# A change to a kernel

A Trainium2 kernel in raw Bass. Each change is traced through the code before it is run; then its result is given, and at the end why.

## The inputs

From the reference program:

~~~python
D_MODEL = 1024
BATCH = 1
SEQ = 1024
DEPTH = 1
DEC_BATCH = 8
DEC_SEQ = 4
PAST_LEN = 1024
PAGE_SIZE = 128
HEAD_DIM = 64
NSA_HEADS = 8
FOX_HEADS = 8
MIX_WIDTH = (NSA_HEADS + FOX_HEADS) * HEAD_DIM
NSA_KV_HEADS = 2
NSA_GROUP = NSA_HEADS // NSA_KV_HEADS
CMP_BLOCK = 32
CMP_STRIDE = 16
CMP_HIDDEN = 2 * HEAD_DIM
SLC_BLOCK = 64
N_SELECT = 16
WINDOW = 512
T5_BUCKETS = 32
T5_EXACT = T5_BUCKETS // 2
T5_MAX_DIST = 128
D_FF = -(-8 * D_MODEL // (3 * 256)) * 256
Q_BLOCK = 128
NORM_EPS = 1e-6
NEG_INF = -1e30
FORCE_SCORE = 1e4
FORGET_BIAS_INIT = 3.0
IN_SIZES = (NSA_HEADS * HEAD_DIM,) + (NSA_KV_HEADS * HEAD_DIM,) * 6 + (3 * NSA_HEADS,) + (FOX_HEADS * HEAD_DIM,) * 3 + (FOX_HEADS,)
IN_COLS = sum(IN_SIZES)
kernel_name = 'nsa_fox_hybrid_step'
_drawn_inputs = setup_inputs
def setup_inputs(seed: int = 0) -> dict:
    key = jax.random.key(seed)
    ks = jax.random.split(key, 32)
    def nrm(k, shape, scale=1.0):
        return scale * jax.random.normal(k, shape, jnp.float32)
    def gain(k, shape):
        return 1.0 + nrm(k, shape, 0.05)
    n_pages = PAST_LEN // PAGE_SIZE
    n_pool = (5 * DEC_BATCH * n_pages) // 4
    n_win = min(WINDOW, PAST_LEN)
    page_table = jax.random.permutation(ks[6], n_pool)[: DEC_BATCH * n_pages].reshape(DEC_BATCH, n_pages).astype(jnp.int32)
    return {
        'x_prompt': nrm(ks[0], (BATCH, SEQ, D_MODEL)),
        'x_sample': nrm(ks[1], (DEC_BATCH, DEC_SEQ, D_MODEL)),
        'cache_nsa_kv': nrm(ks[2], (DEPTH, n_pool, PAGE_SIZE, 4, NSA_KV_HEADS, HEAD_DIM)),
        'cache_fox_kv': nrm(ks[3], (DEPTH, n_pool, PAGE_SIZE, 2, FOX_HEADS, HEAD_DIM)),
        'cache_fox_logf': jax.nn.log_sigmoid(FORGET_BIAS_INIT + nrm(ks[4], (DEPTH, n_pool, PAGE_SIZE, FOX_HEADS))),
        'state_win_kv': nrm(ks[5], (DEPTH, DEC_BATCH, n_win, 2, NSA_KV_HEADS, HEAD_DIM)),
        'page_table': page_table,
        'rel_bias': nrm(ks[7], (T5_BUCKETS, NSA_HEADS), 0.5),
        'norm_mix_pre': gain(ks[8], (DEPTH, D_MODEL)),
        'norm_mix_post': gain(ks[9], (DEPTH, D_MODEL)),
        'norm_ffn_pre': gain(ks[10], (DEPTH, D_MODEL)),
        'norm_ffn_post': gain(ks[11], (DEPTH, D_MODEL)),
        'w_in': nrm(ks[12], (DEPTH, D_MODEL, IN_COLS), D_MODEL ** -0.5),
        'b_gate': nrm(ks[13], (DEPTH, 3, NSA_HEADS), 0.1),
        'b_forget': FORGET_BIAS_INIT + nrm(ks[14], (DEPTH, FOX_HEADS), 0.5),
        'cmp_pe': nrm(ks[15], (DEPTH, 2, CMP_BLOCK, HEAD_DIM), 0.1),
        'cmp_w1': nrm(ks[16], (DEPTH, 2, CMP_BLOCK * HEAD_DIM, CMP_HIDDEN), (CMP_BLOCK * HEAD_DIM) ** -0.5),
        'cmp_w2': nrm(ks[17], (DEPTH, 2, CMP_HIDDEN, HEAD_DIM), CMP_HIDDEN ** -0.5),
        'grp_norm_nsa': gain(ks[18], (DEPTH, NSA_HEADS * HEAD_DIM)),
        'grp_norm_fox': gain(ks[19], (DEPTH, FOX_HEADS * HEAD_DIM)),
        'w_o': nrm(ks[20], (DEPTH, MIX_WIDTH, D_MODEL), MIX_WIDTH ** -0.5),
        'w_ffn_gate': nrm(ks[21], (DEPTH, D_MODEL, D_FF), D_MODEL ** -0.5),
        'w_ffn_up': nrm(ks[22], (DEPTH, D_MODEL, D_FF), D_MODEL ** -0.5),
        'w_ffn_down': nrm(ks[23], (DEPTH, D_FF, D_MODEL), D_FF ** -0.5),
    }
def setup_inputs(seed=0):
    import zlib
    import numpy as np
    out = dict(_drawn_inputs(seed))
    spreads = {}
    factors = {}
    for name, (base, spread) in spreads.items():
        noise = np.random.default_rng([zlib.crc32(name.encode()), seed]).standard_normal(out[name].shape)
        drawn = base * np.exp(spread * noise) if base else spread * noise
        out[name] = jnp.asarray(drawn.astype(out[name].dtype))
    for name, factor in factors.items():
        out[name] = (out[name] * factor).astype(out[name].dtype)
    return out
~~~

## The kernel

This version passes the check below. Parts that the changes do not touch are left out, as marked.

~~~python
import numpy as np
import concourse.bass as bass
from concourse import mybir
from contextlib import ExitStack
F32 = mybir.dt.float32
F32R = mybir.dt.float32r
I32 = mybir.dt.int32
ACT = mybir.ActivationFunctionType
ALU = mybir.AluOpType
AX = mybir.AxisListType
P = 128
D = 1024
KD = D // P
T = 1024
QT = T // P
NS, TS = 8, 4
S = NS * TS
N = T + S
NB = N // 3
DH = 64
H = 8
G, R = 2, 4
PAST = 1024
PAGE = 128
PAGES = PAST // PAGE
WIN = 512
DFF = 2816
FT = DFF // P
CB, CS = 32, 16
NC = PAST // CS - 1
# ... lines 31 to 37 left out
    def __init__(self, sem, names, rounds=1):
        self.sem, self.names, self.per = sem, list(names), len(names)
# ... lines 40 to 48 left out
    def wait(self, eng, name, i=0, back=0):
        if back and not self.slack:
            return
        eng.wait_ge(self.sem, self.at(name, i, back))
# ... lines 53 to 65 left out
        l.update(n0=n, t0=t, stored0=list(stored))
# ... lines 67 to 73 left out
PLAN, NZ, NTURN, NAT_STORED = projection_plan()
TILE = {l["name"]: l["n0"] for l in PLAN}
def program(nc, a, o, c):
# ... lines 77 to 79 left out
    with root:
        def sb(ctx, name, shape, dt=F32):
            return ctx.enter_context(nc.sbuf_tensor(name, shape, dt))
        def sem(name):
            return root.enter_context(nc.semaphore(name))
        psum = root.enter_context(nc.psum_tensor("psum", [P, 8, 512], F32))
        bank = [psum[:, i, :] for i in range(8)]
        zT = nc.dram_tensor("zT", (NZ, P, N), F32).ap()
        vw_nat = nc.dram_tensor("vw_nat", (T, P), F32).ap()
        negck = nc.dram_tensor("negck", (H, T), F32).ap()
        gfT = nc.dram_tensor("gfT", (GF, N), F32).ap()
        bias_tab = nc.dram_tensor("bias_tab", (H, P, 384), F32).ap()
        gates_dram = nc.dram_tensor("gates_dram", (3, NS, H * TS), F32).ap()
        kc_dram = nc.dram_tensor("kc_dram", (G * DH, NC), F32).ap()
        vc_dram = nc.dram_tensor("vc_dram", (NC, G * DH), F32).ap()
        x_dram = nc.dram_tensor("x_dram", (P, KD, N), F32).ap()
        x1_dram = nc.dram_tensor("x1_dram", (P, KD, N), F32).ap()
        oT_dram = nc.dram_tensor("oT_dram", (2 * H * DH, N), F32).ap()
        ident = sb(root, "ident", [P, P])
        ones = sb(root, "ones", [P, P])
        gains = sb(root, "gains", [P, 6, KD])
        eps = sb(root, "eps", [P, 1])
        gf_nat = sb(root, "gf_nat", [P, QT + 1, GF])
# ... lines 103 to 108 stand in the diff
        build_a(nc, a, o, c, env)
        build_b(nc, a, o, c, env)
        with ExitStack() as ffn:
            with ExitStack() as later:
# ... lines 113 to 123 left out
def product(nc, dst, w_hi, w_lo, x_hi, x_lo, start, stop):
    nc.tensor.matmul(dst, w_hi, x_hi, start=start, stop=False)
    nc.tensor.matmul(dst, w_hi, x_lo, start=False, stop=False)
    return nc.tensor.matmul(dst, w_lo, x_hi, start=False, stop=stop)
TURN_BANKS = (0, 1, 2, 6, 7)
EARLY = KD * N + 2 * 2 * PAGES * 2 * P
def early_tiles(nc, ctx):
    w1 = ctx.enter_context(nc.sbuf_tensor("w1", [P, 2, CB, P], F32))
    ctx.enter_context(nc.sbuf_tensor("w1_rest", [P, KD * N - 2 * CB * P], F32))
    return w1, ctx.enter_context(nc.sbuf_tensor("chunks", [P, 2, 2, PAGES, 2 * P], F32))
def page_of(eng, pages, s, p):
    return eng.value_load(pages[0:1, s * PAGES + p:s * PAGES + p + 1], min_val=0, max_val=POOL_PAGES - 1)
def load_sequence(eng, a, pages, chunks, s, done):
    for p in range(PAGES):
        src = a["cache_nsa_kv"][0, bass.ds(page_of(eng, pages, s, p), 1)].rearrange("o p a g d -> (o p) (a g d)")[:, 0:2 * P]
        eng.dma_start(chunks[:, s // 2 % 2, s % 2, p, :], src).then_inc(done, 16)
def build_a(nc, a, o, c, env):
    (y_prompt, y_sample, nsa_kv_prompt, fox_kv_prompt, logf_prompt, win_kv_prompt,
     nsa_kv_sample, fox_kv_sample, logf_sample, win_kv_sample) = o
    ident, ones, gains, gf_nat, bank = (env[k] for k in ("ident", "ones", "gains", "gf_nat", "bank"))
    eps, pages, w1, chunks = (env[k] for k in ("eps", "pages", "w1", "chunks"))
    pages_loaded, w1_loaded, chunk_loaded = (env[k] for k in ("pages_loaded", "w1_loaded", "chunk_loaded"))
    x_dram, zT, vw_nat, negck, gfT = (env[k] for k in ("x_dram", "zT", "vw_nat", "negck", "gfT"))
    sem = env["sem"]
    ctx = ExitStack()
    with ctx:
        def sb(name, shape, dt=F32):
            return ctx.enter_context(nc.sbuf_tensor(name, shape, dt))
        xT = sb("xT", [P, KD, N])
        with ExitStack() as first:
            x_nat = first.enter_context(nc.sbuf_tensor("x_nat", [P, QT, D], F32))
            xs_nat = first.enter_context(nc.sbuf_tensor("xs_nat", [S, D], F32))
# ... lines 156 to 169 left out
        x_hi = sb("x_hi", [P, KD, N], F32R)
        x_lo = sb("x_lo", [P, KD, N], F32R)
# ... lines 172 to 174 left out
        w_hi = sb("w_hi", [P, 2, KD, P], F32R)
        w_lo = sb("w_lo", [P, 2, KD, P], F32R)
# ... lines 177 to 180 left out
        ones_set = sem("ones_set")
# ... lines 182 to 187 left out
        w_split = sem("w_split")
        gf_split = sem("gf_split")
        z_done = sem("z_done")
        z_copied = sem("z_copied")
# ... lines 192 to 222 left out
                def pair(i):
                    for s in range(2):
                        n = i * 2 + (l["n0"] + s)
                        sp.wait_ge(z_copied, n + 3)
                        sp.dma_start(zT[bass.ds(n, 1)].rearrange("o p n -> p (o n)"), z_stage[:, s, :]).then_inc(zt_stored[s], 16)
                    if not l["turn"]:
                        return
                    for s in range(2):
                        m = i * 2 + (l["t0"] + s)
                        sp.wait_ge(turn_copied, m * 3 + 5)
                        done = nat_stored[s]
                        if l["name"] == "win_kv":
                            kv = s
                            sp.dma_start(win_kv_prompt[0, 0].rearrange("(t p) a g d -> p t a (g d)", p=P)[:, :, kv],
                                           nat[:, s, QT // 2:QT, :]).then_inc(done, 16)
                            sp.dma_start(win_kv_sample[0, :, WIN - TS:WIN, kv].rearrange("s t g d -> s t (g d)"),
                                           nat[0:S, s, QT, :]).then_inc(done, 16)
                            if s == 1:
                                sp.dma_start(vw_nat.rearrange("(t p) d -> p t d", p=P), nat[:, s, 0:QT, :]).then_inc(done, 16)
                        else:
                            op, os = (nsa_kv_prompt, nsa_kv_sample) if l["name"] == "nsa_kv" else (fox_kv_prompt, fox_kv_sample)
                            cols = bass.ds(i * 256 + s * P, P)
                            sp.dma_start(op[0, 0].rearrange("(t p) a g d -> p t (a g d)", p=P)[:, :, cols],
                                           nat[:, s, 0:QT, :]).then_inc(done, 16)
                            sp.dma_start(os[0].rearrange("s t a g d -> (s t) (a g d)")[:, cols],
                                           nat[0:S, s, QT, :]).then_inc(done, 16)
# ... lines 249 to 276 left out
                def pair(i):
                    for s in range(2):
                        n = i * 2 + (l["n0"] + s)
                        pool.wait_ge(w_split, n + 1)
                        pool.dma_start(w_ring[:, s], W[:, :, bass.ds(i * 256 + (l["col"] + s * P), P)]).then_inc(w_loaded[s], 16)
# ... lines 282 to 287 left out
        def _(pe):
            pe.sem_inc(z_done, 2)
            pe.wait_ge(ident_loaded, 16)
            def turn_x(t):
                rows = P if t < QT else S
                pe.wait_ge(x_loaded[t // 2], 32 if t < QT else 16)
                for b in range(2):
                    j = 2 * t + b
                    if j >= 5:
                        pe.wait_ge(x_low, j - 4)
                        pe.wait_ge(x_raw, (j - 5) // 2 + 1)
                    for q in range(4):
                        k = 4 * b + q
                        src = x_nat[:, t, k * P:(k + 1) * P] if t < QT else xs_nat[:, k * P:(k + 1) * P]
                        last = nc.tensor.transpose(bank[TURN_BANKS[j % 5]][:, q * P:q * P + rows], src, ident[0:rows, 0:rows])
                    last.then_inc(xt_turned, 1)
            def gates(b):
                tok = slice(b * NB, (b + 1) * NB)
                pe.wait_ge(gf_split, 3)
                pe.wait_ge(x_low, 2 * (((b + 1) * NB - 1) // P) + 2)
# ... lines 308 to 311 left out
            def spread_rstd():
                pe.wait_ge(ones_set, 5)
                pe.wait_ge(inverted, 2)
                pe.wait_ge(x_raw, QT + 1)
                pe.wait_ge(x_low, 2 * QT + 2)
                for t in range(QT + 1):
                    n = P if t < QT else S
                    if t == QT:
                        pe.wait_ge(rstd_ready, 1)
# ... lines 321 to 348 stand in the diff
                        n = i * 2 + (l["n0"] + s)
                        m = i * 2 + (l["t0"] + s)
                        pe.wait_ge(z_copied, n + 3)
                        for part in range(3):
                            pe.wait_ge(turn_copied, m * 3 + (part + 1))
                            for q in range(4 if part < 2 else 1):
                                t = 4 * part + q
                                cols = P if part < 2 else S
                                dst = bank[6 + (part if s == 0 else 1 - part) % 2]
# ... lines 358 to 364 stand in the diff
                    pe.wait_ge(rstd_ready, 3)
                    for t in range(QT + 1):
                        n = P if t < QT else S
# ... lines 368 to 372 left out
        def _(act):
            def tile_of(j):
                t, b = divmod(j, 2)
                rows = P if t < QT else S
# ... lines 377 to 379 left out
            for t in range(QT + 1):
                rows = P if t < QT else S
                for b in range(2):
                    src, ks, tok = tile_of(2 * t + b)
# ... lines 384 to 392 stand in the diff
            act.wait_ge(squared, QT + 1)
            nc.scalar.activation(total[:, :], total[:, :], ACT.Sqrt, bias=eps[:, 0:1], scale=1.0 / D).then_inc(rooted, 1)
            for part in range(3):
                act.wait_ge(spread, part + 1)
                n = 4 * P if part < 2 else S
                nc.scalar.copy(rstd[:, part * 4 * P:part * 4 * P + n], bank[6 + part % 2][:, 0:n]).then_inc(rstd_ready, 1)
# ... lines 399 to 407 left out
            act.sem_inc(turn_copied, 2)
            for l in PLAN:
                if l["name"] == "q_f":
                    act.wait_ge(gf_stored, 80)
                    for kv in range(2):
                        for half in range(2):
                            act.dma_start(w1[half * DH:(half + 1) * DH, kv], a["cmp_w1"][0, kv].rearrange("(t d) n -> d t n", d=DH)).then_inc(w1_loaded, 16)
# ... lines 415 to 419 left out
                def pair(i):
                    for s in range(2):
                        m = i * 2 + (l["t0"] + s)
                        act.wait_ge(nat_stored[s], i * l["per"][s] + l["stored0"][s])
                        for part in range(3):
                            act.wait_ge(turned, m * 3 + (part + 1))
                            src = bank[6 + (part if s == 0 else 1 - part) % 2]
                            if part < 2:
                                nc.scalar.copy(nat[:, s, 4 * part:4 * part + 4, :],
                                               src[:, :].rearrange("p (q n) -> p q n", q=4)).then_inc(turn_copied, 1)
                            else:
                                nc.scalar.copy(nat[0:S, s, QT, :], src[0:S, 0:P]).then_inc(turn_copied, 1)
                loop(act, l["pairs"], pair)
# ... lines 433 to 438 stand in the diff
                ks, tok = slice(4 * b, 4 * b + 4), slice(t * P, t * P + rows)
                src = bank[TURN_BANKS[j % 5]].rearrange("p (q n) -> p q n", q=4)[:, :, 0:rows]
# ... lines 441 to 446 left out
                nc.vector.tensor_tensor(x_lo[:, ks, tok], src, x_hi[:, ks, tok].bitcast(F32), ALU.subtract).then_inc(x_low, 1)
            def split(n, s, load):
                dve.wait_ge(w_loaded[s], load)
                dve.wait_ge(z_done, n + 1)
                nc.vector.tensor_tensor(w_ring[:, s], w_ring[:, s], by_k.to_broadcast([P, KD, P]), ALU.mult).then_inc(w_high, 1)
                dve.wait_ge(w_high, n * 2 + 1)
                nc.vector.tensor_copy(w_hi[:, s], w_ring[:, s]).then_inc(w_high, 1)
                dve.wait_ge(w_high, n * 2 + 2)
                nc.vector.tensor_tensor(w_lo[:, s], w_ring[:, s], w_hi[:, s].bitcast(F32), ALU.subtract).then_inc(w_split, 1)
# ... lines 456 to 463 left out
            dve.wait_ge(gf_split, 2)
# ... lines 465 to 471 stand in the diff
                low(j)
# ... lines 473 to 480 left out
            for b in range(3):
                tok = slice(b * NB, (b + 1) * NB)
                nc.vector.tensor_tensor(gfz[:, tok], bank[3 + b][0:GF, 0:NB], rstd[0:GF, tok], ALU.mult).then_inc(gf_dve, 1)
            dve.wait_ge(gf_dve, 3)
            dve.sem_inc(z_copied, 1)
            dve.wait_ge(gf_act, 1)
            nc.vector.tensor_scalar(lf_min[:, :], gfz[0:H, :], 0.0, None, ALU.min).then_inc(gf_dve, 1)
# ... lines 488 to 491 left out
            nc.vector.tensor_tensor(gfz[0:H, :], lf_min[:, :], lf_abs[:, :], ALU.subtract).then_inc(gf_dve, 1)
# ... lines 493 to 495 left out
            for l in PLAN:
                scale = SCALE if l["name"] in ("q_n", "q_f") else 1.0
                def pair(i, ahead=True):
                    for s in range(2):
                        n = i * 2 + (l["n0"] + s)
                        dve.wait_ge(z_done, n + 3)
                        dve.wait_ge(zt_stored[s], i * 16 + 16 * (l["n0"] // 2 + 1))
                        for b in range(3):
                            tok = slice(b * NB, (b + 1) * NB)
                            last = nc.vector.scalar_tensor_tensor(out=z_stage[:, s, tok], in0=bank[3 * s + b][:, 0:NB], scalar=scale, in1=rstd[:, tok],
                                                                  op0=ALU.mult, op1=ALU.mult)
                        last.then_inc(z_copied, 1)
                        if ahead:
                            split(n + 2, s, i * 16 + 16 * (l["n0"] // 2 + 2))
# ... lines 510 to 518 left out
def loop(eng, count, body):
    if count == 1:
        body(0)
        return
    with eng.Fori(0, count) as i:
        body(i)
SEQ4 = 4
RN = NS // SEQ4
NEW = SEQ4 * TS
L = PAST + TS
LN = PAST + NEW
# ... lines 530 to 569 left out
        self.bank, self.before = {}, {}
# ... lines 571 to 641 left out
FILLS = [(kind, r, n) for r in range(RN) for kind in "KV" for n in range(PAGES)]
def build_b(nc, a, o, c, env):
    (y_prompt, y_sample, nsa_kv_prompt, fox_kv_prompt, logf_prompt, win_kv_prompt,
     nsa_kv_sample, fox_kv_sample, logf_sample, win_kv_sample) = o
    ident, psum, sem, pages, w1, chunks = (env[k] for k in ("ident", "psum", "sem", "pages", "w1", "chunks"))
    pages_loaded, w1_loaded, chunk_loaded = (env[k] for k in ("pages_loaded", "w1_loaded", "chunk_loaded"))
    zT, gfT, oT_dram, bias_tab, kc_dram, vc_dram, gates_dram = (env[k] for k in ("zT", "gfT", "oT_dram", "bias_tab", "kc_dram", "vc_dram", "gates_dram"))
    ctx = ExitStack()
    with ctx:
        def sb(name, shape, dt=F32, where=None):
            return (where or ctx).enter_context(nc.sbuf_tensor(name, shape, dt))
        with ExitStack() as early:
# ... lines 654 to 677 stand in the diff
        lfT = sb("lfT", [32, L])
        ck = sb("ck", [32, L])
        q_nsa = sb("sq_nsa", [P, NS, 32])
        q_fox = sb("sq_fox", [P, NS, 160])
# ... lines 682 to 690 stand in the diff
        bias_s = sb("bias_s", [P, P + TS])
        bias_c = sb("bias_c", [P, NC])
        mask_new = sb("mask_new", [P, TS + 2 * NEW])
        bias_new = sb("bias_new", [P, NEW])
        overlap = sb("overlap", [NC, 16])
# ... lines 696 to 703 stand in the diff
        DVE = Steps(sem("b_dve"), dve_steps())
        ENG = {"A": ACTS, "V": DVE}
        rel_loaded, tab_done, tab_copied, tab_stored = sem("b_rel_loaded"), sem("b_tab_done"), sem("b_tab_copied"), sem("b_tab_stored")
# ... lines 707 to 713 stand in the diff
            f = FILLS.index((kind, r, n))
            eng.wait_ge(ring_loaded[f % SLOTS], 64 * (f // SLOTS + 1))
            return f % SLOTS
        with nc.Block() as block:
            @block.sync
            def _(sp):
                def load_chunks(c):
                    if c >= 2:
                        PE.wait(sp, ("ct", c - 2, 1, 3))
                    if c == 4:
                        sp.dma_start(chunks[:, 0, 0], nsa_kv_prompt[0, 0].rearrange("(t p) a g d -> p t (a g d)", p=P)[:, :, 0:2 * P]).then_inc(chunk_loaded[0], 16)
                        return
                    for b in range(2):
                        load_sequence(sp, a, pages, chunks, 2 * c + b, chunk_loaded[c % 2])
                def load_lf(r):
# ... lines 729 to 735 stand in the diff
                        kind, r0, p0 = FILLS[f - SLOTS]
                        PE.wait(sp, ("kf", r0, p0, SEQ4 - 1) if kind == "K" else ("use_v", r0, p0))
                    at = 0 if which == "K" else 512
                    for q in range(SEQ4):
                        page = page_of(sp, pages, r * SEQ4 + q, p)
                        src = a["cache_fox_kv"][0, bass.ds(page, 1)].rearrange("o p a h d -> (o p) (a h d)")
# ... lines 742 to 753 stand in the diff
                    if r:
                        PE.wait(pool, ("o_nsa", r - 1))
                    for q in range(SEQ4):
                        pool.dma_start(win_rows[:, :, q, :], a["state_win_kv"][0, r * SEQ4 + q].rearrange("(t p) a g d -> p t (a g d)", p=P)).then_inc(win_loaded, 16)
                    for p in range(PAGES):
                        for q in range(SEQ4):
                            page = page_of(pool, pages, r * SEQ4 + q, p)
                            pool.dma_start(nsa_page[:, p, q, :], a["cache_nsa_kv"][0, bass.ds(page, 1)].rearrange("o p a g d -> (o p) (a g d)")[:, 2 * P:4 * P]).then_inc(nsa_loaded[p // 4], 16)
# ... lines 762 to 765 left out
                pool.memset(q_nsa[:, :, :], 0.0).then_inc(cleared, 1)
# ... lines 767 to 772 left out
                with nc.allow_non_contiguous_dma(reason="position embeddings as columns, gates and heads of the sampled tokens"):
                    for kv in range(2):
                        pool.dma_start(pe_cols[:, kv, :], a["cmp_pe"][0, kv].rearrange("t d -> d t")).then_inc(w2_loaded, 16)
# ... lines 776 to 828 left out
                pool.wait_ge(so_stored, 16 * (2 + 4 * H))
            @block.tensor
            def _(pe):
# ... lines 832 to 840 left out
                def position_bias():
                    pe.wait_ge(rel_loaded, 32)
                    pe.wait_ge(cleared, 4)
                    nc.tensor.matmul(psum[0:H, 7, 0:384], rel[:, :], onehot[:, :], start=True, stop=True).then_inc(tab_done, 1)
                    pe.wait_ge(tab_copied, 1)
                    pe.wait_ge(w1_loaded, 64)
# ... lines 847 to 857 stand in the diff
                    for t, count in tiles:
                        pe.wait_ge(chunk_loaded[t % 2], CT_LOADED[t])
                        for kv in range(2):
# ... lines 861 to 869 left out
                    for back in (2, 1):
                        wait_ev(("ct", tiles[-1][0], 1, 2 * tiles[-1][1] - back))
                    for kv in range(2):
                        dst = [bank_of(("hid", st, kv, g)) for g in range(G)]
                        for t in range(CB):
                            first = t // CS
                            for g in range(G):
                                part = slice(g * DH, (g + 1) * DH)
# ... lines 878 to 935 left out
                def nsa_values(r):
# ... lines 937 to 940 left out
                    pe.wait_ge(v_new_loaded, 16 * V_NEW_LOADS)
# ... lines 942 to 945 left out
                    for n in range(4):
                        for q in range(SEQ4):
                            nc.tensor.matmul(dst[rows_of(q), 0:P], ptT[:, r, PT["win"] + n, rows_of(q)], win_rows[:, n, q, P:2 * P], start=False, stop=False)
                    for q in range(SEQ4):
                        nc.tensor.matmul(dst[rows_of(q), 0:P], ptT[0:NC, r, PT["cmp"], rows_of(q)], vc[:, r * SEQ4 + q, :], start=False, stop=False)
                    nc.tensor.matmul(dst[:, 0:P], ptT[0:NEW, r, PT["win"] + 4, :], v_new[:, r, P:2 * P], start=False, stop=False)
# ... lines 952 to 958 stand in the diff
                        for k in range(4):
                            last = nc.tensor.transpose(dst[0:32, k * P:(k + 1) * P], lf_rows[:, r, 4 * half + k].rearrange("p q h -> p (q h)"), ident[:, :])
                        PE.done(last, job)
                    job = ("s_cmp", r)
# ... lines 963 to 968 left out
                    pe.wait_ge(win_loaded, 64 * (r + 1))
# ... lines 970 to 1104 left out
            def _(act):
                def turn_done(job):
                    _, r, _ = job
                    PE.wait(act, job)
                    src = psum[:, B.bank[job], :]
# ... lines 1110 to 1121 left out
                for st in range(2):
                    for job, engine, _ in compress_jobs():
                        if engine == "A" and job[0] == "ct" and CT_TILES[job[1]][0] == st:
                            evict_ct(act, nc.scalar.copy, ACTS, job)
                    for kv in range(2):
# ... lines 1127 to 1133 stand in the diff
                            ACTS.done(nc.scalar.activation(hidden[:, kv, g, 0:n], psum[:, B.bank[job], 0:n], ACT.Gelu_apprx_tanh, bias=pe_bias[:, kv:kv + 1]), ("ev", job))
                for r in range(RN):
                    evict_keys(act, nc.scalar.copy, ACTS, ("kw", r, 0))
                    exponent("cmp", r, s_cmp, 0)
# ... lines 1138 to 1162 left out
            def _(dve):
# ... lines 1164 to 1178 left out
                for st in range(2):
                    for job, engine, _ in compress_jobs():
                        if engine == "V" and job[0] == "ct" and CT_TILES[job[1]][0] == st:
                            evict_ct(dve, nc.vector.tensor_copy, DVE, job)
                            if job[1:] == (0, 1, 3):
# ... lines 1184 to 1191 stand in the diff
                    for s in SETS[st]:
                        DVE.done(nc.vector.tensor_copy(vc[:, s, :], bank(("vc", s))[0:NC, 0:P]), ("ev", ("vc", s)))
                dve.wait_ge(setup_loaded, 16 * SETUP_LOADS)
                dve.wait_ge(new_loaded, 16 * NEW_LOADS)
# ... lines 1196 to 1237 left out
                    DVE.done(nc.vector.tensor_copy(s_slc[:, 0:512], psum[:, B.bank["s_slc", r, 0], :]), ("ev", ("s_slc", r, 0)))
# ... lines 1239 to 1253 left out
                    DVE.done(nc.vector.tensor_reduce(stat[:, 13:14], choice[:, 1, 0:14], AX.X, ALU.max), ("last", r))
# ... lines 1255 to 1269 left out
                            DVE.done(nc.vector.tensor_copy(s_fox[:, 0:512], psum[:, B.bank["s_fox", r, 0], :]), ("ev", ("s_fox", r, 0)))
                        if n == 5:
                            DVE.done(nc.vector.tensor_copy(o_nsa[:, :], bank(("o_nsa", r))[:, 0:P]), ("ev", ("o_nsa", r)))
# ... lines 1273 to 1276 left out
                    DVE.done(nc.vector.tensor_copy(s_fox[:, 512:1024], psum[:, B.bank["s_fox", r, 1], :]), ("ev", ("s_fox", r, 1)))
# ... lines 1278 to 1290 left out
    for hp in range(PAIRS):
# ... lines 1292 to 1316 left out
    for u, (hp, m, kind, e) in enumerate(UNITS):
# ... lines 1318 to 1327 left out
    hp, m = divmod(macro, QT)
# ... lines 1329 to 1335 left out
    for hp, m, kind, e in UNITS:
# ... lines 1337 to 1370 left out
def pool_order():
    names = [("table", 0), ("table", 1), ("mask", 0, 0), ("mask", 0, 1)]
    for macro in range(MACROS):
        hp, m = divmod(macro, QT)
        if macro + 1 < MACROS:
            names += [("mask", macro + 1, e) for e in range(2)]
        if m == 2 and hp + 1 < PAIRS:
# ... lines 1378 to 1383 stand in the diff
    return dict(q_fox=sb("q_fox", [P, 2, 2, T]), k_fox=sb("k_fox", [P, 2, 2, T]), v_fox=sb("v_fox", [P, 2, 2, QT, DH]),
                decay=sb("decay", [P, 2, 2, T]), bias=sb("bias", [P, H, 2 * P]), causal=sb("causal", [P, P]), band=sb("band", [P, P]))
def build_c(nc, a, o, c, env, mixT, low):
    (y_prompt, y_sample, nsa_kv_prompt, fox_kv_prompt, logf_prompt, win_kv_prompt,
     nsa_kv_sample, fox_kv_sample, logf_sample, win_kv_sample) = o
    ident, gf_nat, psum = (env[k] for k in ("ident", "gf_nat", "psum"))
# ... lines 1390 to 1395 stand in the diff
        def sb(name, shape, dt=F32):
# ... lines 1397 to 1414 stand in the diff
        neg_max_c = sb("neg_max_c", [P, 2, 8])
        denom = sb("denom", [P, 2, 6])
        denom_c = sb("denom_c", [P, 2, 2, 8])
        factor = sb("factor", [P, 2, 8])
        slots = [psum[:, 2 * b:2 * b + 2, :].rearrange("p b n -> p (b n)") for b in range(2)]
# ... lines 1420 to 1427 stand in the diff
        turned, copied = sem("c_turned"), {"A": sem("c_copied_act"), "V": sem("c_copied_dve")}
        summed, weighed_set = sem("c_summed"), sem("c_weighed_set")
# ... lines 1430 to 1450 left out
        with nc.Block() as block:
            @block.sync
            def _(sp):
# ... lines 1454 to 1464 stand in the diff
                        sp.dma_start(decay[:, hp % 2, e, :], negck[h:h + 1, :].to_broadcast([P, T])).then_inc(fox_loaded[hp % 2], 16)
                        for half in range(2):
                            part = slice(half * DH, (half + 1) * DH)
                            sp.dma_start(q_fox[part, hp % 2, e, :], rows[h * DH + TILE["q_f"] * P:(h + 1) * DH + TILE["q_f"] * P, 0:T]).then_inc(fox_loaded[hp % 2], 16)
                            sp.dma_start(k_fox[part, hp % 2, e, :], rows[h * DH + TILE["fox_kv"] * P:(h + 1) * DH + TILE["fox_kv"] * P, 0:T]).then_inc(fox_loaded[hp % 2], 16)
                        sp.dma_start(v_fox[:, hp % 2, e], fox_kv_prompt[0, 0, :, 1, h, :].rearrange("(t p) d -> p t d", p=P)).then_inc(fox_loaded[hp % 2], 16)
                for half in range(2):
# ... lines 1472 to 1491 stand in the diff
            def _(pe):
                pe.wait_ge(filled, 2)
                def scores(u):
# ... lines 1495 to 1498 left out
                    if kind == "cmp":
                        if e == 0:
                            pe.wait_ge(q_loaded[hp % 2], 64 * (hp // 2 + 1) + (64 if hp % 2 == 0 else 0))
                        for j in range(4):
                            for par in range(2):
                                i = QT - 1 - 2 * j - par
                                part = slice(par * DH, (par + 1) * DH)
# ... lines 1506 to 1519 left out
                    for half in range(2):
                        part = slice(half * DH, (half + 1) * DH)
# ... lines 1522 to 1775 left out
    def __init__(self, env, prefix, n, banks, sums=True):
        s = env["sem"]
        self.nc, self.env, self.n, self.banks = env["nc"], env, n, banks
# ... lines 1779 to 1782 left out
    def act(self, act, src, ready, sq, rstd, free=None):
# ... lines 1784 to 1817 left out
            last = nc.tensor.matmul(self.env["psum"][:, self.banks + b, 0:NB], self.env["ones"][:, :], ssum[:, b * NB:(b + 1) * NB],
                                    start=True, stop=True)
        last.then_inc(self.total, 1)
def build_d(nc, a, env, xT, m_hi, m_lo):
    x_dram, x1_dram, gains, psum, sem = (env[k] for k in ("x_dram", "x1_dram", "gains", "psum", "sem"))
    ctx = ExitStack()
    with ctx:
        def sb(name, shape, dt=F32):
            return ctx.enter_context(nc.sbuf_tensor(name, shape, dt))
# ... lines 1827 to 1832 left out
        w_hi = sb("d_w_hi", [P, 2, KD, P], F32R)
        w_lo = sb("d_w_lo", [P, 2, KD, P], F32R)
# ... lines 1835 to 1837 left out
        w_high, w_split = sem("d_w_high"), sem("d_w_split")
# ... lines 1839 to 1975 left out
    x1_dram, gains, psum, sem, ident = (env[k] for k in ("x1_dram", "gains", "psum", "sem", "ident"))
    y_prompt, y_sample = o[0], o[1]
    ctx = ExitStack()
    with ctx:
        def sb(name, shape, dt=F32):
            return ctx.enter_context(nc.sbuf_tensor(name, shape, dt))
# ... lines 1982 to 2034 left out
def build_e(nc, a, env, hf_hi, hf_lo, yT):
    psum, sem = env["psum"], env["sem"]
    ctx = ExitStack()
    with ctx:
        hT = ctx.enter_context(nc.sbuf_tensor("hT", [P, FT, N], F32))
        with ExitStack() as one:
            def sb(name, shape, dt=F32):
                return one.enter_context(nc.sbuf_tensor(name, shape, dt))
# ... lines 2043 to 2108 left out
        with ExitStack() as two:
            def sb(name, shape, dt=F32):
                return two.enter_context(nc.sbuf_tensor(name, shape, dt))
            FG = 2
# ... lines 2113 to 2239 left out
~~~

## The check

Each version is built for the chip and then run in the instruction-level simulator with its race detector on. The run must end, and the outputs must be finite and agree with the reference within bounds. A version can fail by a data race, a semaphore race, a deadlock, NaN or inf, wrong values, a read of memory that it has not written, or a refusal by the build. The simulator fills memory that was never written with NaN and refuses most reads of bytes that still belong to an earlier tile. The race detector takes semaphore waits and drains, with what follows from them, as order. Queue order serves between TensorE's matmuls and transposes, except in the row-tile case below; on another engine it does not order a compute instruction's write after an earlier compute instruction's read, whatever the distance. It also counts as data races, when nothing orders them, two engines on one PSUM bank and 32-partition quadrant, reads included; two matmuls from different row tiles of one tiling mode into one bank and quadrant; and two Pool instructions in which different Q7 cores both read or both write the same 16 partitions, the cores being counted from each operand's start partition. A wait on an engine's compute instruction covers its earlier compute instructions. Most reads of SBUF or PSUM bytes last written under another tensor's name are refused, padding included.

## Change 1, to the kernel above

~~~diff
--- before.py
+++ after.py
@@ -103,6 +103,10 @@
         pages = sb(root, "pages", [1, NS * PAGES], I32)
         with ExitStack() as early:
             w1, chunks = early_tiles(nc, early)
+        with ExitStack() as early:
+            q_nsa, k_slc, k_win, v_slc, v_win = query_tiles(nc, early)
+        q_loaded = [sem(f"c_q_loaded{hp}") for hp in range(2)]
+        kv_loaded = sem("c_kv_loaded")
         pages_loaded, w1_loaded = sem("pages_loaded"), sem("w1_loaded")
         chunk_loaded = [sem(f"chunk_loaded{n}") for n in range(2)]
         env = dict(locals())
@@ -321,28 +325,27 @@
                     last = nc.tensor.matmul(bank[6 + t // 4 % 2][:, t % 4 * P:t % 4 * P + n], ones[0:n, :], diag[0:n, t, 0:n], start=True, stop=True)
                     if t % 4 == 3 or t == QT:
                         last.then_inc(spread, 1)
-            for t in range(4):
+            for t in range(5):
                 turn_x(t)
             gates(0)
-            for t in range(4, 7):
+            for t in range(5, QT + 1):
                 turn_x(t)
             gates(1)
-            for t in range(7, QT + 1):
-                turn_x(t)
             gates(2)
-            spread_rstd()
             for l in PLAN:
+                def project(i, s):
+                    n = i * 2 + (l["n0"] + s)
+                    pe.wait_ge(w_split, n + 3)
+                    pe.wait_ge(z_copied, n + 1)
+                    for b in range(3):
+                        for k in range(KD):
+                            tok = slice(b * NB, (b + 1) * NB)
+                            last = product(nc, bank[3 * s + b][:, 0:NB], w_hi[:, s, k, :], w_lo[:, s, k, :],
+                                           x_hi[:, k, tok], x_lo[:, k, tok], k == 0, k == KD - 1)
+                    last.then_inc(z_done, 1)
                 def pair(i):
                     for s in range(2):
-                        n = i * 2 + (l["n0"] + s)
-                        pe.wait_ge(w_split, n + 3)
-                        pe.wait_ge(z_copied, n + 1)
-                        for b in range(3):
-                            for k in range(KD):
-                                tok = slice(b * NB, (b + 1) * NB)
-                                last = product(nc, bank[3 * s + b][:, 0:NB], w_hi[:, s, k, :], w_lo[:, s, k, :],
-                                               x_hi[:, k, tok], x_lo[:, k, tok], k == 0, k == KD - 1)
-                        last.then_inc(z_done, 1)
+                        project(i, s)
                     if not l["turn"]:
                         return
                     for s in range(2):
@@ -358,7 +361,13 @@
                                 last = nc.tensor.transpose(dst[0:cols, q * P:(q + 1) * P],
                                                            z_stage[:, s, t * P:t * P + cols], ident[:, :])
                             last.then_inc(turned, 1)
-                loop(pe, l["pairs"], pair)
+                if l is PLAN[0]:
+                    project(0, 0)
+                    spread_rstd()
+                    project(0, 1)
+                    pair(1)
+                else:
+                    loop(pe, l["pairs"], pair)
                 if l is PLAN[0]:
                     pe.wait_ge(gf_act, 4)
                     pe.wait_ge(gf_dve, 8)
@@ -384,9 +393,10 @@
                     nc.scalar.copy(x_hi[:, ks, tok], src).then_inc(x_high, 1)
                     if b == 0:
                         nc.scalar.copy(xT[:, ks, tok], src).then_inc(x_raw, 1)
-                if t == 0:
-                    act.wait_ge(ones_set, 5)
-                else:
+            act.wait_ge(ones_set, 5)
+            for t in range(QT + 1):
+                rows = P if t < QT else S
+                if t:
                     act.wait_ge(squared, t)
                 nc.scalar.activation(square[0:rows, :], x_nat[:, t, :] if t < QT else xs_nat[:, :], ACT.Square,
                                      accum_out=total[0:rows, t:t + 1]).then_inc(squared, 1)
@@ -433,6 +443,7 @@
         @block.vector
         def _(dve):
             by_k = gains[:, 0, :].unsqueeze(2)
+            dve.sem_inc(w_split, 2)
             def low(j):
                 t, b = divmod(j, 2)
                 rows = P if t < QT else S
@@ -465,7 +476,6 @@
             nc.vector.tensor_tensor(w_gf_lo[:, :, :], w_gf[:, :, :], w_gf_hi[:, :, :].bitcast(F32), ALU.subtract).then_inc(gf_split, 1)
             for j in range(4, 14):
                 low(j)
-            dve.sem_inc(w_split, 2)
             dve.sem_inc(z_copied, 1)
             split(0, 0, 16)
             for j in range(14, 2 * QT + 2):
@@ -654,24 +664,30 @@
             sb("early_space", [P, EARLY], where=early)
             chunksT = sb("chunksT", [P, 2, CS, 5, DH], where=early)
             hidden = sb("hidden", [P, 2, G, 5 * NC], where=early)
+        kT_fox = sb("kT_fox", [P, 12, 512])
+        s_win, s_slc = sb("s_win", [P, WIN + NEW]), sb("s_slc", [P, LN])
+        s_cmp = sb("s_cmp", [P, NC])
+        p_imp = sb("p_imp", [P, NC])
+        impT = sb("impT", [NC, P])
+        o_nsa = sb("so_nsa", [P, P])
+        o_nsaT = sb("so_nsaT", [P, P])
+        sb("w1_after", [P, KD * N - 12 * 512 - WIN - NEW - LN - 2 * 64 - 3 * P])
         fox_ring = sb("fox_ring", [P, SLOTS, SEQ4, 512])
-        kT_fox = sb("kT_fox", [P, 12, 512])
         ptT = sb("ptT", [P, RN, 24, P])
-        s_win, s_slc, s_fox = sb("s_win", [P, WIN + NEW]), sb("s_slc", [P, LN]), sb("s_fox", [P, LN])
+        s_fox = sb("s_fox", [P, LN])
         o_fox = sb("so_fox", [P, 512])
         o_foxT = sb("so_foxT", [P, 512])
+        nsa_page = sb("nsa_page", [P, PAGES, SEQ4, 2 * P])
+        win_rows = sb("win_rows", [P, WIN // P, SEQ4, 2 * P])
         w2k = sb("w2k", [P, 3 * DH])
         w2v = sb("w2v", [P, DH])
         pe_cols = sb("pe_cols", [DH, 2, CB])
-        pe_row = sb("pe_row", [1, 2 * P])
         pe_bias = sb("pe_bias", [P, 2])
         rel = sb("rel", [33, H])
         onehot = sb("onehot", [33, 384])
         bias_vec = sb("bias_vec", [H, 384])
         kc = sb("kc", [P, 9 * NC])
         vc = sb("vc", [NC, 9, P])
-        nsa_page = sb("nsa_page", [P, PAGES, SEQ4, 2 * P])
-        win_rows = sb("win_rows", [P, WIN // P, SEQ4, 2 * P])
         lf_rows = sb("lf_rows", [P, RN, PAGES, SEQ4, H])
         kT_nsa = sb("kT_nsa", [P, 3, 512])
         lf_new = sb("lf_new", [32, RN, TS])
@@ -682,9 +698,6 @@
         k_new = sb("k_new", [P, 6, S])
         v_new = sb("v_new", [NEW, RN, 2 * P + 512])
         gates = sb("gates", [P, RN, 3])
-        s_cmp = sb("s_cmp", [P, NC])
-        p_imp = sb("p_imp", [P, NC])
-        impT = sb("impT", [NC, P])
         stat = sb("stat", [P, 16])
         choice = sb("choice", [P, 4, 16])
         iota = sb("iota", [P, 16])
@@ -696,8 +709,6 @@
         group_sum = sb("group_sum", [P, P])
         neg_pick = sb("neg_pick", [32, SEQ4, 32])
         imp_rows = sb("imp_rows", [P, 16])
-        o_nsa = sb("so_nsa", [P, P])
-        o_nsaT = sb("so_nsaT", [P, P])
         B = Banks(B_JOBS)
         PE = Steps(sem("b_pe"), pe_steps())
         ACTS = Steps(sem("b_act"), act_steps())
@@ -707,7 +718,8 @@
         w2_loaded, cleared = sem("b_w2_loaded"), sem("b_cleared")
         setup_loaded, bias_c_set = sem("b_setup_loaded"), sem("b_bias_c_set")
         nsa_loaded = [sem(f"b_nsa_loaded{n}") for n in range(2)]
-        lf_loaded, win_loaded, new_loaded, v_new_loaded = sem("b_lf_loaded"), sem("b_win_loaded"), sem("b_new_loaded"), sem("b_v_new_loaded")
+        lf_loaded = [sem(f"b_lf_loaded{r}") for r in range(RN)]
+        win_loaded, new_loaded, v_new_loaded = sem("b_win_loaded"), sem("b_new_loaded"), sem("b_v_new_loaded")
         ring_loaded = [sem(f"b_ring_loaded{n}") for n in range(SLOTS)]
         so_stored = sem("b_so_stored")
         def ring_wait(eng, kind, r, n):
@@ -729,7 +741,7 @@
                     for p in range(PAGES):
                         for q in range(SEQ4):
                             page = page_of(sp, pages, r * SEQ4 + q, p)
-                            sp.dma_start(lf_rows[:, r, p, q, :], a["cache_fox_logf"][0, bass.ds(page, 1)].rearrange("o p h -> (o p) h")).then_inc(lf_loaded, 16)
+                            sp.dma_start(lf_rows[:, r, p, q, :], a["cache_fox_logf"][0, bass.ds(page, 1)].rearrange("o p h -> (o p) h")).then_inc(lf_loaded[r], 16)
                 def fill(f):
                     which, r, p = FILLS[f]
                     if f >= SLOTS:
@@ -742,12 +754,18 @@
                         sp.dma_start(fox_ring[:, f % SLOTS, q, :], src[:, at:at + 512]).then_inc(ring_loaded[f % SLOTS], 16)
                 for chunk_tile in (2, 3, 4):
                     load_chunks(chunk_tile)
-                    if chunk_tile > 2:
-                        load_lf(chunk_tile - 3)
+                load_lf(0)
+                PE.wait(sp, ("ct", 4, 1, 1))
+                for f in range(4):
+                    fill(f)
+                load_lf(1)
                 PE.wait(sp, ("vc", 8))
                 DVE.wait(sp, ("ev", ("vc", 8)))
-                for f in range(len(FILLS)):
+                for f in range(4, len(FILLS)):
                     fill(f)
+                PE.wait(sp, ("o_nsa", RN - 1))
+                load_queries(sp, env, 0)
+                load_shared(sp, env, nsa_kv_prompt)
             @block.gpsimd
             def _(pool):
                 def load_nsa(r):
@@ -847,11 +865,7 @@
                     pe.wait_ge(w2_loaded, 64)
                     for kv in range(2):
                         for t in range(CB):
-                            last = nc.tensor.matmul(psum[0:1, 7, kv * P:(kv + 1) * P], pe_cols[:, kv, t:t + 1], w1[0:DH, kv, t, :], start=(t == 0), stop=(t == CB - 1))
-                    last.then_inc(tab_done, 1)
-                    pe.wait_ge(tab_copied, 2)
-                    for kv in range(2):
-                        last = nc.tensor.transpose(psum[:, 7, kv:kv + 1], pe_row[0:1, kv * P:(kv + 1) * P], ident[0:1, 0:1])
+                            last = nc.tensor.matmul(psum[:, 7, kv:kv + 1], w1[0:DH, kv, t, :], pe_cols[:, kv, t:t + 1], start=(t == 0), stop=(t == CB - 1))
                     last.then_inc(tab_done, 1)
                 def compress(st):
                     tiles = [(t, count) for t, (of, _, count) in enumerate(CT_TILES) if of == st]
@@ -952,7 +966,7 @@
                     last = nc.tensor.matmul(dst[:, 0:P], ptT[0:NEW, r, PT["slc"] + 8, :], v_new[:, r, 0:P], start=False, stop=True)
                     PE.done(last, job)
                 def keys(r):
-                    pe.wait_ge(lf_loaded, 512 * (r + 1))
+                    pe.wait_ge(lf_loaded[r], 512)
                     for half in range(2):
                         job = ("lf", r, half)
                         dst = bank_of(job)
@@ -1127,7 +1141,7 @@
                         for g in range(G):
                             job = ("hid", st, kv, g)
                             n = len(SETS[st]) * NC
-                            act.wait_ge(tab_copied, 3)
+                            act.wait_ge(tab_copied, 2)
                             PE.wait(act, job)
                             if st:
                                 PE.wait(act, ("vc", 3))
@@ -1184,8 +1198,6 @@
                                 dve.wait_ge(tab_done, 1)
                                 nc.vector.tensor_copy(bias_vec[:, :], psum[0:H, 7, 0:384]).then_inc(tab_copied, 1)
                                 dve.wait_ge(tab_done, 2)
-                                nc.vector.tensor_copy(pe_row[:, :], psum[0:1, 7, 0:2 * P]).then_inc(tab_copied, 1)
-                                dve.wait_ge(tab_done, 3)
                                 nc.vector.tensor_copy(pe_bias[:, :], psum[:, 7, 0:2]).then_inc(tab_copied, 1)
                     n, first = len(SETS[st]) * NC, SETS[st][0] * NC
                     DVE.done(nc.vector.tensor_copy(kc[:, first:first + n], bank(("kc", st))[:, 0:n]), ("ev", ("kc", st)))
@@ -1378,6 +1390,29 @@
             names += [("table", 2 * hp + 2 + e) for e in range(2)]
         names += [("factor", macro), ("sum", macro, 0), ("sum", macro, 1)]
     return names
+C_FIRST = H * 120 + 2 * 2 * 4 * DH + 2 * 2 * 4 * P
+C_QUERY = 2 * 2 * T + 2 * G * T + 2 * G * QT * DH
+def query_tiles(nc, ctx):
+    def sb(name, shape):
+        return ctx.enter_context(nc.sbuf_tensor(name, shape, F32))
+    sb("behind_mix", [P, 3 * KD * N + C_FIRST])
+    return sb("q_nsa", [P, 2, 2, T]), sb("k_slc", [P, G, T]), sb("k_win", [P, G, T]), sb("v_slc", [P, G, QT, DH]), sb("v_win", [P, G, QT, DH])
+def load_queries(sp, env, hp):
+    rows = env["zT"].rearrange("n p t -> (n p) t")
+    for e in range(2):
+        src = rows[(2 * hp + e) * DH + TILE["q_n"] * P:(2 * hp + e + 1) * DH + TILE["q_n"] * P, 0:T]
+        for half in range(2):
+            sp.dma_start(env["q_nsa"][half * DH:(half + 1) * DH, hp % 2, e, :], src).then_inc(env["q_loaded"][hp % 2], 16)
+def load_shared(sp, env, nsa_kv_prompt):
+    rows = env["zT"].rearrange("n p t -> (n p) t")
+    done = env["kv_loaded"]
+    for half in range(2):
+        part = slice(half * DH, (half + 1) * DH)
+        sp.dma_start(env["k_slc"][part, :, :], rows[(TILE["nsa_kv"] + 2) * P:(TILE["nsa_kv"] + 3) * P, 0:T].rearrange("(g d) t -> d g t", g=G)).then_inc(done, 16)
+        sp.dma_start(env["k_win"][part, :, :], rows[TILE["win_kv"] * P:(TILE["win_kv"] + 1) * P, 0:T].rearrange("(g d) t -> d g t", g=G)).then_inc(done, 16)
+    for g in range(G):
+        sp.dma_start(env["v_slc"][:, g], nsa_kv_prompt[0, 0, :, 3, g, :].rearrange("(t p) d -> p t d", p=P)).then_inc(done, 16)
+        sp.dma_start(env["v_win"][:, g], env["vw_nat"].rearrange("(t p) (g d) -> p t g d", p=P, g=G)[:, :, g, :]).then_inc(done, 16)
 def low_tiles(nc, ctx):
     def sb(name, shape, dt=F32):
         return ctx.enter_context(nc.sbuf_tensor(name, shape, dt))
@@ -1390,6 +1425,7 @@
     zT, vw_nat, negck, oT_dram, bias_tab, kc_dram, vc_dram = (env[k] for k in ("zT", "vw_nat", "negck", "oT_dram", "bias_tab", "kc_dram", "vc_dram"))
     sem = env["sem"]
     rows = zT.rearrange("n p t -> (n p) t")
+    q_nsa, k_slc, k_win, v_slc, v_win, q_loaded, kv_loaded = (env[k] for k in ("q_nsa", "k_slc", "k_win", "v_slc", "v_win", "q_loaded", "kv_loaded"))
     q_fox, k_fox, v_fox, decay, bias, causal, band = (low[k] for k in ("q_fox", "k_fox", "v_fox", "decay", "bias", "causal", "band"))
     ctx = ExitStack()
     with ctx:
@@ -1397,18 +1433,14 @@
             return ctx.enter_context(nc.sbuf_tensor(name, shape, dt))
         bias_cmp = sb("bias_cmp", [P, H, 120])
         bias_cx = sb("bias_cx", [P, 2, 2, 4, DH])
-        q_nsa = sb("q_nsa", [P, 2, 2, T])
-        k_slc = sb("k_slc", [P, G, T])
-        k_win = sb("k_win", [P, G, T])
+        outT = sb("outT", [P, 2, 4, P])
+        weighed = sb("weighed", [P, 2, 4, P])
+        sb("c_query", [P, C_QUERY])
         k_cmp = sb("k_cmp", [P, G, DH])
-        v_slc = sb("v_slc", [P, G, QT, DH])
-        v_win = sb("v_win", [P, G, QT, DH])
         v_cmp = sb("v_cmp", [P, 2, G * DH])
         probs = sb("probs", [P, 4, T])
         probsT = sb("probsT", [P, 4, T])
         cmpT = sb("cmpT", [P, 2, 2, 512])
-        outT = sb("outT", [P, 2, 4, P])
-        weighed = sb("weighed", [P, 2, 4, P])
         o_sum = sb("o_sum", [P, 2, P])
         parts = sb("parts", [P, 4, 4])
         neg_max = sb("neg_max", [P, 4])
@@ -1420,8 +1452,6 @@
         ring = [psum[:, 4 + b, :] for b in range(3)]
         outs = psum[:, 7, :]
         tables_loaded, filled = sem("c_tables_loaded"), sem("c_filled")
-        kv_loaded = sem("c_kv_loaded")
-        q_loaded = [sem(f"c_q_loaded{hp}") for hp in range(2)]
         fox_loaded = [sem(f"c_fox_loaded{hp}") for hp in range(2)]
         sampled_loaded = sem("c_sampled_loaded")
         scored, part_done, max_done, exp_done = sem("c_scored"), sem("c_part_done"), sem("c_max_done"), sem("c_exp_done")
@@ -1454,11 +1484,6 @@
                 flat = bias_tab.rearrange("h q x -> h (q x)")[:, 127:127 + P * 383].rearrange("h (q x) -> q h x", x=383)
                 sp.dma_start(bias[:, :, :], flat[:, :, 0:2 * P]).then_inc(tables_loaded, 16)
                 sp.wait_ge(filled, 2)
-                def load_q(hp):
-                    for e in range(2):
-                        src = rows[(2 * hp + e) * DH + TILE["q_n"] * P:(2 * hp + e + 1) * DH + TILE["q_n"] * P, 0:T]
-                        for half in range(2):
-                            sp.dma_start(q_nsa[half * DH:(half + 1) * DH, hp % 2, e, :], src).then_inc(q_loaded[hp % 2], 16)
                 def load_fox(hp):
                     for e in range(2):
                         h = 2 * hp + e
@@ -1472,20 +1497,12 @@
                     part = slice(half * DH, (half + 1) * DH)
                     sp.dma_start(k_cmp[part, :, 0:NC], kc_dram.rearrange("(g d) n -> d g n", g=G)).then_inc(q_loaded[0], 16)
                     sp.dma_start(v_cmp[half * DH:half * DH + NC, half, :], vc_dram).then_inc(q_loaded[0], 16)
-                load_q(0)
-                for half in range(2):
-                    part = slice(half * DH, (half + 1) * DH)
-                    sp.dma_start(k_slc[part, :, :], rows[(TILE["nsa_kv"] + 2) * P:(TILE["nsa_kv"] + 3) * P, 0:T].rearrange("(g d) t -> d g t", g=G)).then_inc(kv_loaded, 16)
-                    sp.dma_start(k_win[part, :, :], rows[TILE["win_kv"] * P:(TILE["win_kv"] + 1) * P, 0:T].rearrange("(g d) t -> d g t", g=G)).then_inc(kv_loaded, 16)
                 load_fox(0)
-                for g in range(G):
-                    sp.dma_start(v_slc[:, g], nsa_kv_prompt[0, 0, :, 3, g, :].rearrange("(t p) d -> p t d", p=P)).then_inc(kv_loaded, 16)
-                    sp.dma_start(v_win[:, g], vw_nat.rearrange("(t p) (g d) -> p t g d", p=P, g=G)[:, :, g, :]).then_inc(kv_loaded, 16)
                 sp.dma_start(mixT[:, :, T:N], oT_dram.rearrange("(k p) n -> p k n", p=P)[:, :, T:N]).then_inc(sampled_loaded, 16)
                 for hp in range(1, PAIRS):
                     if hp >= 2:
                         sp.wait_ge(summed, summed_through(last_pair((hp - 1) * QT - 1)))
-                    load_q(hp)
+                    load_queries(sp, env, hp)
                     load_fox(hp)
                 sp.wait_ge(sampled_loaded, 16)
             @block.tensor
~~~

### Trace

1. Hunks in order.
   - Root: adds `query_tiles`, `q_loaded`, `kv_loaded`.
   - A, PE: five turns before `gates(0)`, four more before `gates(1)`; `project(0, 0)` (banks 0-2) goes before `spread_rstd` (banks 6, 7), and PLAN[0] is unrolled.
   - A, ACT: squares move behind all copies. A, DVE: `sem_inc(w_split, 2)` goes first.
   - B, tiles: `kT_fox`, `s_win`, `s_slc`, `s_cmp`, `p_imp`, `impT`, `o_nsa`, `o_nsaT` and `w1_after` go to the base; `nsa_page` and `win_rows` move down; `pe_row` goes.
   - B, order: `lf_loaded` per round; fills 0-3 early; query and shared loads at the end of SP; position bias by matrix-vector matmuls, `tab_copied` 2 instead of 3.
   - C: the loads and tiles are replaced by helpers and a `c_query` placeholder.

2. Turns and gates. `turn_x(4)` has j = 8, 9 and needs x_low 4, 5. The vector engine reaches `low(4)` after gf_split, which no printed line makes depend on a gate matmul. `turn_x(8)` has j = 16, 17 and needs x_low 12, 13 and x_raw 6, 7. `low(14)` follows `split(0, 0, 16)`, which needs z_done 1 (PE gave 2) and w_loaded. `gates(1)` needs 2*(703//128)+2 = 12 and `gates(2)` needs 2*(1055//128)+2 = 18, with all 18 turns already issued. No cycle appears.

3. Can `project(0, 0)` overwrite turn banks still being read? Its own waits are w_split 3 (2 + 1 from split) and z_copied 1. The wait in `gates(2)` on x_low 18 comes earlier on the same queue and covers every vector read. On ACT, j = 16 copies to x_hi, then to xT (x_raw 9), then x_high for j = 17. `low(17)` subtracts x_hi of j = 17, so it must follow that x_high; its wait line is among those left out. A wait on that instruction covers the earlier xT copy, so x_low 18 implies x_raw 9. `project(0, 0)` also gets its x_hi and x_lo data from this.

4. Does `project(0, 1)` find its banks free? z_copied 2 comes after the vector engine multiplies banks 3-5 by rstd, which needs the spread. PE runs `spread_rstd` before `project(0, 1)`, and `split(0, 0)` precedes low(14). Neither engine waits backwards.

5. Unrolling covers only i = 0 and i = 1 and skips pair 0's turns. This needs a first PLAN entry with two pairs and no turn. A q projection of 512 columns is four tiles, so two pairs, and the turned names handled are win_kv, nsa_kv and fox_kv. The planner itself is left out; the sizes agree with q_n or q_f first.

6. Squares later means x_nat lives longer. Writers that depend on total, rstd or z_stage come after squared 9. The first square keeps ones_set 5, and later ones keep `squared, t`. Their x_nat data was loaded before the turns that ACT has waited for. `w_hi` and `w_lo` are allocated behind x_lo and may be written earlier.

7. Early `sem_inc(w_split, 2)` frees the weight loads at once. Is w_ring over x_nat? Its allocation line is left out, so no overlap can be claimed; the split still waits w_loaded. This stays a residual risk.

8. B base layout, in floats. KD*N = 8448, w1 = 8192, rest 256, chunks 8448..16640. New tiles: 6144 + 528 + 1040 + 64 + 64 + 128*3 = 8224, where 63 floats (252 bytes) pad to 256 bytes. `w1_after` is 8448 - 6144 - 512 - 16 - 1040 - 128 - 384 = 224. The sum is 8448, so fox_ring starts exactly on chunks, and four slots of 2048 end at 16640, where chunksT begins.

9. Fills 0-3 overwrite chunks after `("ct", 4, 1, 1)`. Tile 4 has one sequence, hence per kv jobs 0 and 1; (1, 1) is the last, matching `2 * tiles[-1][1] - back`. PE waited chunk_loaded for every tile, so reads and the earlier DMA writes are both ordered. Slot 4 onward overlaps chunksT and keeps the waits on vc 8 and its eviction.

10. s_cmp, p_imp, impT and o_nsa now lie over w1. ACT runs both compress rounds before `exponent("cmp", r, s_cmp, 0)`, and s_cmp needs a PE score job placed after the compression matmuls. A wait on that PE instruction covers the last w1 read. The others follow from those scores.

11. nsa_page and win_rows are loaded from Pool early. chunksT is 2*16*5*64 = 10240, ending at 26880; hidden is 1260, ending about 28140. SLOTS is not printed. The old order put w2k at 15920 + 2048*SLOTS, which must lie beyond hidden, so SLOTS is at least 6. With 6, nsa_page starts at 8448 + 12288 + 6144 + 1040 + 1024 = 28944, clear of hidden.

12. Query tiles start at 25344 + C_FIRST (960 + 1024 + 2048 = 4032) = 29376 and end 10240 later at 39616. nsa_page spans 28944..37136 and win_rows ends at 41232. The region is therefore wholly inside those two. Their last reads are the value matmuls before `PE.done(last, job)` for o_nsa, and SP waits `("o_nsa", RN - 1)`. PE has waited `win_loaded` and both `nsa_loaded` semaphores, so no old load is in flight.

13. In C, bias_cmp, bias_cx, outT and weighed total 4032 floats, and `c_query` is 4096 + 4096 + 2048 = 10240. The placeholder matches the root tiles if C starts 3*KD*N above the base. mixT plus two further KD*N tiles gives that; the low tiles sum to 16640, within 16896. Reads use the same names as the DMA writes.

14. Counts: q_loaded[0] gets 64 from B and 64 from k_cmp/v_cmp, and hp 0 waits 128; hp 2 waits 192. kv_loaded still gets 8 loads. zT, vw_nat and the prompt cache were stored in A. Each lf_loaded[r] gets 32*16 = 512.

15. Bias matmul: lhsT [64, 128], rhs [64, 1], output [128, 1], fp32, legal. The second start clears bits, not data, as the Trainium skill's PSUM page states, so column 0 stays. tab_copied 1 guards bank 7; the vector engine waits tab_done 2 and raises tab_copied to 2, which ACT now awaits. This matches the removed pe_row steps.

16. SBUF in B shrinks by 256 and grows by 224 plus rounding; C keeps its total. Two-engine bank sharing gains no new case.

17. Forecast: a pass. The riskiest new access is the query DMA over nsa_page/win_rows, closed by `PE.wait(sp, ("o_nsa", RN - 1))`. Doubt remains on the place of w_ring, should it lie over x_nat, which would give a data race.

Verdict before the run: it passes the check (chance of passing: 77 in 100).

### Result

The version passed the check. It also gave the right result on a Trainium2 chip.

## Why change 1 passed

A near version failed with a semaphore race:

~~~text
SemaphoreRace: SP (I-3843) increments semaphore 158:b_lf_loaded from 512 to 528 and is not ordered after PE (I-7761)'s wait for it >= 512, which can be met by SP (I-3170) (incremented it to 16), SP (I-3184) (incremented it to 32), SP (I-3198) (incremented it to 48), SP (I-3212) (incremented it to 64), SP (I-3226) (incremented it to 80), SP (I-3240) (incremented it to 96), SP (I-3254) (incremented it to 112), SP (I-3268) (incremented it to 128), SP (I-3282) (incremented it to 144), SP (I-3296) (incremented it to 160), SP (I-3310) (incremented it to 176), SP (I-3324) (incremented it to 192), SP (I-3338) (incremented it to 208), SP (I-3352) (incremented it to 224), SP (I-3366) (incremented it t [cut]
~~~

From that version to this one:

~~~diff
--- before.py
+++ after.py
@@ -719,5 +719,6 @@
         setup_loaded, bias_c_set = sem("b_setup_loaded"), sem("b_bias_c_set")
         nsa_loaded = [sem(f"b_nsa_loaded{n}") for n in range(2)]
-        lf_loaded, win_loaded, new_loaded, v_new_loaded = sem("b_lf_loaded"), sem("b_win_loaded"), sem("b_new_loaded"), sem("b_v_new_loaded")
+        lf_loaded = [sem(f"b_lf_loaded{r}") for r in range(RN)]
+        win_loaded, new_loaded, v_new_loaded = sem("b_win_loaded"), sem("b_new_loaded"), sem("b_v_new_loaded")
         ring_loaded = [sem(f"b_ring_loaded{n}") for n in range(SLOTS)]
         so_stored = sem("b_so_stored")
@@ -741,5 +742,5 @@
                         for q in range(SEQ4):
                             page = page_of(sp, pages, r * SEQ4 + q, p)
-                            sp.dma_start(lf_rows[:, r, p, q, :], a["cache_fox_logf"][0, bass.ds(page, 1)].rearrange("o p h -> (o p) h")).then_inc(lf_loaded, 16)
+                            sp.dma_start(lf_rows[:, r, p, q, :], a["cache_fox_logf"][0, bass.ds(page, 1)].rearrange("o p h -> (o p) h")).then_inc(lf_loaded[r], 16)
                 def fill(f):
                     which, r, p = FILLS[f]
@@ -966,5 +967,5 @@
                     PE.done(last, job)
                 def keys(r):
-                    pe.wait_ge(lf_loaded, 512 * (r + 1))
+                    pe.wait_ge(lf_loaded[r], 512)
                     for half in range(2):
                         job = ("lf", r, half)
~~~

The change could most easily have broken at the forget-gate page loads, which SP now issues in two separated rounds: `load_lf(0)`, a PE wait, four fills, `load_lf(1)`. Each round makes 8*4 = 32 loads of 16, or 512.

In the near version both rounds raised one `lf_loaded`, and `keys(0)` waited for 512. The message names the fault: SP's increment "from 512 to 528" is not ordered after PE's wait for 512. That increment is likely the first load of round 1. SP never waits on `lf_loaded` between the rounds, so the increment is not ordered after the increments that the wait counts either. The full 512 of round 0 could therefore include round 1 increments while a round 0 load is outstanding. The DMA page of the Trainium skill warns of exactly this for in-flight DMAs sharing a semaphore.

`lf_loaded[r]` with `pe.wait_ge(lf_loaded[r], 512)` closes it: only the 32 loads of round r can meet that wait, and 512 is their full total. The rule comes from the message and the skill page.

The kernel before the change also used one semaphore, with `load_lf(1)` directly behind `load_chunks(4)` and ahead of every fill, and it passed. No printed line shows what ordered the later increments after the wait there, or after the increments that it counted, and the place of the `keys(0)` call is left out, so what let it pass cannot be named.

The trace in hindsight. The forecast was right. Step 14 touches the decisive place: "Each lf_loaded[r] gets 32*16 = 512" is correct, but it does not say why a shared count would race, and step 17 ranks the query DMA as the riskiest access instead. Step 10 closes `s_cmp` but not `kT_fox`, `s_win` or `s_slc`, which also lie in the first 8448 floats; "The others follow from those scores" rests on an unprinted job order. Step 5 guesses the first plan entry, steps 6 and 7 rest on left-out allocations, step 3 on an unprinted wait, and steps 11 and 12 take SLOTS = 6, where 6 is only a lower bound. The pass settles the step 7 doubt about `w_ring` for the checker; the correct chip run is further evidence.

To carry over. When a change moves one of several DMA rounds that count on a single semaphore, check each intermediate wait: it is enough that it can be met only by its own round's increments, and that later increments are ordered after it or after the increments that it counts; another semaphore also serves.
